# Modulated transformer block with gated FFNs, delta-rule scans and attention

A Trainium2 kernel in Tile, and a series of changes to it. Each change is traced through the code, then its result is given.

The kernel applies a gated FFN to the `x` and `ctx` tokens, then delta-rule scans with attention, then a second gated FFN. For most matrix products each fp32 operand is split into a high and a low part, and TensorE sums three products of the parts in PSUM; ScalarE and VectorE evacuate, normalise and gate the sums. The generator `ada_gen` computes the modulation columns of sections 2 to 8 in small steps between other work, eight steps to a section, and sends the gate rows to DRAM tiles in `gates`, from which later DMAs broadcast them over the partitions. Tiles of one tag share a fixed number of slots, and semaphores derived from tracked reads and writes order the engines and the DMAs. `tc.issue_after` adds ordering edges on one engine where the schedule needs them.

## The inputs

The reference program's inputs, by name, type and shape:

~~~text
x: float32 [1, 512, 1024]
c: float32 [1, 1024]
ctx: float32 [1, 256, 1024]
c_ctx: float32 [1024]
w_ada: float32 [1, 1024, 9216]
b_ada: float32 [1, 9216]
ln_g: float32 [1, 3, 1024]
ln_b: float32 [1, 3, 1024]
ffn1_w_in: float32 [1, 1024, 5632]
ffn1_w_out: float32 [1, 2816, 1024]
w_in: float32 [1, 1024, 5648]
na_rpb: float32 [1, 8, 15, 31]
gdn_conv_w: float32 [1, 5, 1536]
gdn_a_log: float32 [1, 2, 4]
gdn_dt_bias: float32 [1, 2, 4]
gdn_norm_w: float32 [1, 128]
w_pa: float32 [1, 512, 1024]
w_pb: float32 [1, 512, 1024]
w_o: float32 [1, 1024, 1024]
ffn2_w_in: float32 [1, 1024, 5632]
ffn2_w_out: float32 [1, 2816, 1024]
~~~

## The kernel

This version passes the check below. Parts that the changes do not touch are left out, as marked.

~~~python
from contextlib import nullcontext
import math
from contextlib import ExitStack
import numpy as np
import concourse.bass as bass
import concourse.tile as tile
from concourse import mybir
F32 = mybir.dt.float32
F32R = mybir.dt.float32r
AF = mybir.ActivationFunctionType
ALU = mybir.AluOpType
AX = mybir.AxisListType.X
PSUM = bass.MemoryType.PSUM
DRAM = bass.MemoryType.DRAM
P = 128
D = 1024
KT = D // P
NX = 512
NCT = 256
NF = 22
HF = NF // 2
EPS = 1e-6
ALPHA = 2.0 ** 0.25
NEG = -1.0e30
NA_C0 = (0, 8, 24, 32)
FWD_CH = (0, 1, 2, 3, 4, 5)
BWD_CH = (1, 0, 5, 4, 3, 2)
MSTR = P * P + P
C_MF = 0
C_MB = 128
C_U = 256
C_L = 384
C_SL = 512
C_SF = 640
C_N = 768
SEC = {"qa": 0, "ka": 512, "va": 1024, "q": 1536, "k": 2048, "v": 2560, "z": 3072, "ab": 3584, "ga": 3600, "gb": 4624}
def _win_index():
    tiles, idx = [], {}
    for name, n in (("k", 4), ("v", 4), ("q", 4), ("va", 4), ("ka", 4), ("qa", 4), ("z", 4), ("ga", 8), ("gb", 8)):
        for m in range(n):
            idx[(name, m)] = len(tiles)
            tiles.append(SEC[name] + m * P)
    return tiles, idx
WIN_COLS, WIN_IDX = _win_index()
def body(ctx, tc, I, out, dbg=None):
    nc = tc.nc
    V, S, G, T = nc.vector, nc.scalar, nc.gpsimd, nc.tensor
    dbg = dbg or {}
    def pool(name, side="left", space=None):
        kw = dict(name=name, bufs=1, reuse_waits="tile")
        if space is not None:
            kw["space"] = space
        else:
            kw["side"] = side
        g = tc.tile_pool(**kw)
        st = ExitStack()
        p = st.enter_context(g)
        return p, st.close
    uid = [0]
    def tl(p, shape, tag, bufs=1, dt=F32):
        uid[0] += 1
        return p.tile(list(shape), dt, name=f"{tag}_{uid[0]}", tag=tag, bufs=bufs)
    def tt(e, o, a, b, op):
        e.tensor_tensor(o, a, b, op)
# ... lines 65 to 67 left out
    dp, close_dp = pool("dp", space=DRAM)
    ident_t = tl(cp, [P, P], "ident")
    ident = ident_t[:]
    one_row = tl(cp, [1, P], "one_row")
    G.memset(one_row[:], 1.0)
# ... lines 73 to 76 left out
    bcol = tl(cp, [P, 72], "bcol")
    colx = tl(cp, [P, 72], "colx")
    colc = tl(cp, [P, 72], "colc")
    marks = {}
    def rsqrt_eps(sp, src, n, scale=None, eng=G):
        ve = tl(sp, [P, n], f"ve{n}", 4)
        if scale is None:
            marks["ve"] = eng.tensor_scalar(ve[:], src, EPS, None, op0=ALU.add).ins
        else:
            G.tensor_scalar(ve[:], src, scale, EPS, op0=ALU.mult, op1=ALU.add)
        rs = tl(sp, [P, n], f"rs{n}", 4)
        G.tensor_tensor(rs[:], ve[:], mhalf[:, 0:n], ALU.pow)
        return rs
    def ln_stats(sp, src):
        st = tl(sp, [P, 2, 6], "bst", 4)
        V.bn_stats(st[:, 0, :], src[:, 0:512])
        V.bn_stats(st[:, 1, :], src[:, 512:1024])
        mv = tl(sp, [P, 2], "bmv", 4)
        V.bn_aggr(mv[:], st[:])
        return mv, rsqrt_eps(sp, mv[:, 1:2], 1, eng=V)
    def ln_norm(sp, dst, src, act=False, eng=V):
        mv, rs = ln_stats(sp, src)
        if act:
            nb = tl(sp, [P, 1], "nb", 4)
            marks["nb"] = V.tensor_scalar(nb[:], mv[:, 0:1], rs[:, 0:1], -1.0, op0=ALU.mult, op1=ALU.mult).ins
            marks["y"] = S.activation(dst, src[:], AF.Identity, bias=nb[:, 0:1], scale=rs[:, 0:1]).ins
        else:
            eng.tensor_scalar(dst, src[:], mv[:, 0:1], rs[:, 0:1], op0=ALU.subtract, op1=ALU.mult)
    def split(src, hi, lo, behind=()):
        with tc.issue_after(behind[0]) if behind and behind[0] else nullcontext():
            S.copy(hi, src)
        with tc.issue_after(behind[1]) if behind else nullcontext():
            V.tensor_tensor(lo, src, hi.bitcast(F32), ALU.subtract)
    def to_u(tp, pp, xn, uh, ul, c0, scale, shift, tag="u32", behind=()):
        u32 = tl(tp, [P, KT, P], tag)
        for hb in range(2):
            ps = tl(pp, [P, 4, P], "ps", 8)
            for q in range(4):
                k = hb * 4 + q
                T.transpose(ps[:, q, :], xn[:, k * P:(k + 1) * P], ident)
            for q in range(4):
                k = hb * 4 + q
                S.activation(u32[:, k, :], ps[:, q, :], AF.Identity, bias=shift[:, k:k + 1], scale=scale[:, k:k + 1])
            ks = slice(hb * 4, hb * 4 + 4)
            split(u32[:, ks], uh[:, ks, c0:c0 + P], ul[:, ks, c0:c0 + P], behind)
        return u32
    class Stream:
        def __init__(self, wp, srcs, bufs, ahead):
            self.wp, self.srcs, self.bufs, self.ahead = wp, list(srcs), bufs, ahead
            self.q, self.i, self.extra, self.raw, self.behind = [], 0, {}, None, {}
        def fill(self, n):
            while len(self.q) < n and self.i < len(self.srcs):
                src, p, bufs, rp, rb = self.srcs[self.i], self.wp, self.bufs, self.wp, self.bufs
                if isinstance(src, tuple):
                    if src[1] not in self.extra:
                        return
                    p, bufs, rp, rb = self.extra[src[1]]
                    src = src[0]
                c = src.shape[-1]
                raw = self.raw() if self.raw else tl(rp, [P, D], "wr", rb)
                nc.sync.dma_start(raw[:, 0:c], src)
                hi = tl(p, [P, D], "wh", bufs, F32R)
                lo = tl(p, [P, D], "wl", bufs, F32R)
                split(raw[:, 0:c], hi[:, 0:c], lo[:, 0:c], self.behind.get(self.i, ()))
                self.q.append((hi, lo))
                self.i += 1
        def get(self, ahead=None):
            self.fill((self.ahead if ahead is None else ahead) + 1)
            return self.q.pop(0)
    def mm3(ps, wh, wl, uh, ul, nk=KT):
        for k in range(nk):
            mm3k(ps, wh, wl, uh, ul, k, nk)
    def mm3k(ps, wh, wl, uh, ul, k, nk=KT):
        a, b = wh[:, k * P:k * P + P], wl[:, k * P:k * P + P]
        T.matmul(ps, a, uh[:, k, :], start=(k == 0), stop=False)
        T.matmul(ps, a, ul[:, k, :], start=False, stop=False)
        marks["mm"] = T.matmul(ps, b, uh[:, k, :], start=False, stop=(k == nk - 1)).ins
    def down(pp, ws, hs, ntt, kl, pre=(), between=None, after=None, pieces=0, post=(), n=None):
        banks = [[tl(pp, [P, 512], "ps", 8) for _ in range(2)] for _ in range(ntt)]
        done = [0] * ntt
        def one(i, t, wh, wl, cols=((0, 0, 512), (1, 0, 512)), first=None, last=None):
            hh, hl = hs[i]
            if first is None:
                first, last = done[t] == 0, done[t] == nk - 1
                done[t] += 1
            sl = slice(t * P, (t + 1) * P)
            for j, (a, b) in enumerate(((hh, wh), (hh, wl), (hl, wh))):
                for d, c0, c1 in cols:
                    T.matmul(banks[t][d][:, c0:c1], a[:, sl], b[:, d * 512 + c0:d * 512 + c1], start=first and j == 0, stop=last and j == 2)
        nk = n or len(hs)
        n = nk - len(pre) - len(post)
        for j, (i, w) in enumerate(list(pre) + [(i, None) for i in range(n - kl)]):
            w = w or ws.get()
            for t in range(ntt):
                one(i, t, *w)
            if between:
                between(j)
        tail = list(post)
        if kl:
            ws.fill(kl)
            tail = [(i, ws.get(0)) for i in range(n - kl, n)] + tail
        if tail:
            for t in range(ntt):
                if pieces and t == ntt - 1:
                    n = 1024 // pieces
                    for c in range(0, 1024, n):
                        for j, (i, w) in enumerate(tail):
                            one(i, t, *w, ((c // 512, c % 512, c % 512 + n),), False, j == len(tail) - 1)
                    continue
                for j, (i, w) in enumerate(tail):
                    one(i, t, *w)
                    if after:
                        after(t, j, banks[t])
        return banks, tail
    def to_row(sp, cols, row):
        t = tl(sp, [P, KT], "row")
        S.activation(t[:], cols, AF.Copy, scale=0.5)
        nc.sync.dma_start(row.rearrange("k p -> p k"), t[:])
    def bcast_row(dst, row):
        nc.sync.dma_start(dst[:], row.rearrange("k p -> (k p)")[None].broadcast_to([P, D]))
    def load_ln(p, i):
        g = tl(p, [P, D], "lng")
        b = tl(p, [P, D], "lnb")
        nc.sync.dma_start(g[:], I["ln_g"][i:i + 1, :].broadcast_to([P, D]))
        nc.sync.dma_start(b[:], I["ln_b"][i:i + 1, :].broadcast_to([P, D]))
        return g, b
    def post_ln(sp, t, g, b):
        mv, rs = ln_stats(sp, t)
        V.scalar_tensor_tensor(t[:], t[:], mv[:, 0:1], g[:], op0=ALU.subtract, op1=ALU.mult)
        marks["x2"] = V.scalar_tensor_tensor(t[:], t[:], rs[:, 0:1], b[:], op0=ALU.mult, op1=ALU.add).ins
    def ffn_unit(tp, pp, A, B, uh, ul, n, hh, hl):
        pa = tl(pp, [P, n], "ps", 8)
        pb = tl(pp, [P, n], "ps", 8)
        mm3(pa[:], A[0], A[1], uh, ul)
        mm3(pb[:], B[0], B[1], uh, ul)
        glu(tp, pa, pb, n, hh, hl)
    gated_by = [None]
    def glu(tp, pa, pb, n, hh, hl):
        s = tl(tp, [P, NX], "fs", 2)
        S.activation(s[:, 0:n], pa[:], AF.Silu)
        gated_by[0] = V.tensor_tensor(s[:, 0:n], s[:, 0:n], pb[:], ALU.mult).ins
        split(s[:, 0:n], hh[:, 0:n], hl[:, 0:n])
    def dot_cols(tp, raw, crow, col, c):
        pr = tl(tp, [P, D], "adap")
        V.scalar_tensor_tensor(pr[:], raw[:], 1.0, crow, op0=ALU.mult, op1=ALU.mult, accum_out=col[:, c:c + 1])
    def spread_crow(pp, r, w):
        ps = [tl(pp, [P, 512], "ps", PSB[0]) for _ in range(2)]
        for d in range(2):
            T.matmul(ps[d][:], one_row[:], r[0:1, w, d * 512:(d + 1) * 512], start=True, stop=True)
        for d in range(2):
            S.activation(r[:, w, d * 512:(d + 1) * 512], ps[d][:], AF.Silu)
    def ada_gen(tps, raw_of, crow):
        for sec in range(2, 9):
            which = [(0, colx)] + ([(1, colc)] if sec < 5 else [])
            sl = slice(sec * 8, sec * 8 + 8)
            for k in range(KT):
                raw = raw_of[0]()
                nc.sync.dma_start(raw[:], I["w_adaT"][sec * KT + k])
                for w, col in which:
                    dot_cols(tps[0], raw, crow[:, w], col, sec * 8 + k)
                if k < KT - 1:
                    yield
            for w, col in which:
                V.scalar_tensor_tensor(col[:, sl], col[:, sl], float(sec % 3 == 1), bcol[:, sl], op0=ALU.add, op1=ALU.add)
                if (w, sec) in gates:
                    to_row(tps[0], col[:, sl], gates[(w, sec)])
            yield
    def secs(col, s):
        return col[:, s * 8:s * 8 + 8]
    wp, close_wp = pool("w")
    WB = 2
    wx, close_wx = pool("w1x")
    cr, close_cr = pool("cr1")
    crow = tl(cr, [P, 2, D], "crow")
    N1 = 8
    N2 = NF - N1
    CX = 384
    L0, L1, K0, K1 = slice(0, CX), slice(CX, 2 * CX), slice(0, 4), slice(4, 8)
# ... lines 255 to 258 left out
    tl(up, [P, 48], "gap2")
    row_tile = lambda dt: tl(up, [P, 2, CX], "ur", 14, dt)
    ur = dict((k, row_tile(F32)) for j in range(4) for k in (j, j + 4))
    uxh, uxl = uh[:, :, 0:NX], ul[:, :, 0:NX]
    uch, ucl = uh[:, :, NX:], ul[:, :, NX:]
    tp, close_tp = pool("t1")
    hxp, close_hxp = pool("hx1", "right")
    st0, close_st0 = pool("st0", "right")
    raws = [0]
    def raw1():
        raws[0] += 1
        k = raws[0] % 5
        return tl(tp, [P, D], "wr") if k == 0 else tl(tp, [P, D], "ra", 2) if k > 2 else tl(wp, [P, D], "wr", WB)
    def rows(w, ks):
        return [w[k * P:(k + 1) * P, :] for k in ks]
    def tok_src(kind, t):
        return I["x" if kind == "x" else "ctx"][t * P:(t + 1) * P, :]
    xn = {"x": [], "c": []}
    def modulate_k(pp, kind, k):
        w, col, c0, n = (0, colx, 0, NX) if kind == "x" else (1, colc, NX, NCT)
        for sec in range(2):
            raw = raw1()
            nc.sync.dma_start(raw[:], I["w_adaT"][sec * KT + k])
            dot_cols(tp, raw, crow[:, w], col, sec * 8 + k)
        for sec in range(2):
            s = sec * 8 + k
            V.scalar_tensor_tensor(col[:, s:s + 1], col[:, s:s + 1], float(sec), bcol[:, s:s + 1], op0=ALU.add, op1=ALU.add)
        ps = tl(pp, [P, n], "ps", PSB[0])
        for t, x_t in enumerate(xn[kind]):
            T.transpose(ps[:, t * P:(t + 1) * P], x_t[:, k * P:(k + 1) * P], ident)
        u32 = ur[k][:].rearrange("p a n -> p (a n)")[:, c0:c0 + n]
        S.activation(u32, ps[:], AF.Identity, bias=col[:, k:k + 1], scale=col[:, 8 + k:9 + k])
        split(u32, uh[:, k, c0:c0 + n], ul[:, k, c0:c0 + n])
    def order1():
        t = lambda fs: [I["up1"][2 * f + j] for f in fs for j in range(2)]
        dn = lambda a, b: rows(I["dn1"], range(a, b))
        o = t(range(F0, N1)) + t(range(N1)) + dn(0, N1) + dn(0, N1 - 2)
        return [(w, "x") if j % 3 == 1 else w for j, w in enumerate(o)]
    def h_x():
        h = tl(hxp, [P, 2, NX], "hx", N1, F32R)
        return h[:, 0], h[:, 1]
    def h_c():
        h = tl(hcp, [P, 2, NCT], "hc", N1, F32R)
        return h[:, 0], h[:, 1]
    F0, KC, KL1, KL2 = 3, 2, 6, 6
    ADA2 = (2,) * 13 + (0,)
    ADA3 = (3, 3, 3, 2, 2, 2, 2, 2)
    PSB = [2]
    pp0, close_pp0 = pool("pp0", space=PSUM)
    nc.scalar.dma_start(crow[0:1], I["c_row"])
    for t in range(4):
        x_t = tl(st0, [P, D], f"x{t}")[:]
        (nc.scalar if t % 2 else nc.sync).dma_start(x_t, tok_src("x", t))
        xn["x"].append(x_t)
    nc.scalar.dma_start(ident, I["ident"])
    spread_crow(pp0, crow, 0)
    for x_t in xn["x"]:
        ln_norm(tp, x_t, x_t, act=True)
    nc.sync.dma_start(bcol[:], I["b_col"])
    w0, acc0 = [], []
    raw0 = [tl(tp, [P, 3, 512], "s")[:].rearrange("p a n -> p (a n)")[:, 0:D], tl(hxp, [P, 2, NX], "hx", N1, F32R)[:].rearrange("p a n -> p (a n)").bitcast(F32)]
    def start_f(f):
        for j in range(2):
            raw = raw0[j]
            nc.sync.dma_start(raw, I["up1"][2 * f + j])
            if 2 * f + j < 3:
                hi, lo = [(tl(wp, [P, D], n, WB, F32R) if 2 * f + j < 2 else tl(wx, [P, D], n, 1, F32R))[:] for n in ("wh", "wl")]
            else:
                hi, lo = [tl(hxp, [P, 2, NX], "hx", N1, F32R)[:].rearrange("p a n -> p (a n)") for _ in range(2)]
            split(raw, hi, lo)
            w0.append((hi, lo))
            acc0.append(tl(pp0, [P, NX], "acc", 2 * F0))
    def start_mm(i, k):
        (wh, wl), ps, sl = w0[i], acc0[i][:], slice(k * P, (k + 1) * P)
        T.matmul(ps, wh[:, sl], uxh[:, k, :], start=(k == 0), stop=False)
        T.matmul(ps, wh[:, sl], uxl[:, k, :], start=False, stop=False)
        T.matmul(ps, wl[:, sl], uxh[:, k, :], start=False, stop=(k == KT - 1))
    for k in range(KT):
        modulate_k(pp0, "x", k)
        if k < F0:
            start_f(k)
        for i in range(len(w0)):
            for kk in range(0 if k < F0 and i >= 2 * k else k, k + 1):
                start_mm(i, kk)
    hx, hc = [], []
    for f in range(F0):
        hx.append(h_x())
        glu(tp, acc0[2 * f], acc0[2 * f + 1], NX, *hx[-1])
    close_pp0()
    PSB[0] = 8
    pp, close_pp = pool("pp1", space=PSUM)
    ws = Stream(wp, order1(), WB, 1)
    ws.raw = raw1
    ws.extra["x"] = (wx, 1, None, 0)
    spread_crow(pp, crow, 1)
    for t in range(2):
        raw = raw1()
        nc.sync.dma_start(raw[:], tok_src("c", t))
        xn["c"].append(tl(st0, [P, D], f"x{t}")[:])
        ln_norm(tp, xn["c"][t], raw, act=True)
    gates = {k: tl(dp, [8, P], "gate")[:] for k in ((0, 2), (1, 2), (0, 5), (0, 8))}
    ada_tp, ada_raw = [tp], [raw1]
    ada = ada_gen(ada_tp, ada_raw, crow)
    def ada_step(n=1):
        for _ in range(n):
            next(ada, None)
    for f in range(F0, N1):
        hx.append(h_x())
        ffn_unit(tp, pp, ws.get(), ws.get(), uxh, uxl, NX, *hx[-1])
        for k in range(KC * (f - F0), min(KC * (f - F0 + 1), KT)):
            modulate_k(pp, "c", k)
    ada_step()
    trow = {}
    def sums(k):
        a, b, c, d = ur[k][:, 0], ur[k][:, 1], ur[k + 4][:, 0], ur[k + 4][:, 1]
        for o, i0, i1 in ((a, b, a), (b, d, b), (d, d, a), (c, c, d)):
            V.tensor_tensor(o, i0, i1, ALU.subtract)
        split(b, uh[:, k, L1], ul[:, k, L1])
        for i, t in ((5, a), (6, d), (4, c)):
            trow[i, k] = r = row_tile(F32R)
            split(t, r[:, 0], r[:, 1])
    close_st0()
    hcp, close_hcp = pool("hc1", "right")
    for f in range(N1):
        hc.append(h_c())
        ffn_unit(tp, pp, ws.get(), ws.get(), uch, ucl, NCT, *hc[-1])
        ada_step(1 - f % 2)
    accd = tl(dp, [6, P, D], "accd")
    def t_sums(j):
        if j < 4:
            sums(j)
        ada_step()
        if j == 3:
            load_g(0)
    class Seven:
        def __init__(self, f):
            self.f, self.w = f, {}
            self.ra, self.rb = tl(tp, [P, D], "ra", 2), tl(wp, [P, D], "wr", WB)
            nc.sync.dma_start(self.ra[:], I["up1"][2 * f])
            nc.sync.dma_start(self.rb[:], I["up1"][2 * f + 1])
        def keep(self, src, hi, lo, ns):
            split(src, hi, lo)
            for j, n in enumerate(ns):
                c = slice(512 * j, 512 * j + 512)
                self.w[n] = hi[:, c], lo[:, c]
        def prep_a(self):
            self.keep(self.ra[:], tl(wx, [P, D], "wh", 1, F32R)[:], tl(wx, [P, D], "wl", 1, F32R)[:], (1, 2))
        def prep_s(self):
            s, rb = sraw[0], self.rb
            V.tensor_tensor(s[:, 0:512], rb[:, 0:512], rb[:, 512:], ALU.add)
            V.tensor_tensor(s[:, 512:D], s[:, 0:512], self.ra[:, 0:512], ALU.subtract)
            self.keep(s[:, 0:D], tl(wp, [P, D], "wh", WB, F32R)[:], tl(wp, [P, D], "wl", WB, F32R)[:], (5, 6))
        def prep_3(self):
            s = sraw[0]
            V.tensor_tensor(s[:, D:], self.ra[:, 512:], s[:, 512:D], ALU.subtract)
            self.keep(s[:, D:], tl(tp, [P, 512], "fs", 2, F32R)[:], tl(tp, [P, 512], "fs", 2, F32R)[:], (3,))
        def prep_b(self):
            ra, rb = self.ra, self.rb
            V.tensor_tensor(rb[:, 0:512], ra[:, 0:512], rb[:, 0:512], ALU.subtract)
            self.keep(rb[:], tl(wp, [P, D], "wh", WB, F32R)[:], tl(wp, [P, D], "wl", WB, F32R)[:], (7, 4))
        def product(self, i):
            ps = tl(pp, [P, CX], "ps", 8)
            wh, wl = self.w[i]
            for k, (mh, ml) in enumerate(moved[i]):
                a, b = wh[:, k * P:(k + 1) * P], wl[:, k * P:(k + 1) * P]
                T.matmul(ps[:], a, mh, start=k == 0, stop=False)
                T.matmul(ps[:], a, ml, start=False, stop=False)
                T.matmul(ps[:], b, mh, start=False, stop=k == 3)
            return ps[:]
        def run(self, r):
            c1, c2 = parts[self.f % 2]
            c11, c12, c21, c22 = c1[:, 0], c1[:, 1], c2[:, 0], c2[:, 1]
            p = self.product(1)
            S.copy(c11, p)
            p2 = self.product(2)
            if r:
                r.prep_a()
            p5 = self.product(5)
            S.copy(c22, p5)
            V.tensor_tensor(c21, c11, self.product(6), ALU.add)
            V.tensor_tensor(c11, c11, p2, ALU.add)
            V.tensor_tensor(c12, c21, c22, ALU.add)
            if r:
                r.prep_s()
            V.tensor_tensor(c12, c12, self.product(3), ALU.add)
            S.activation(c1[:], c1[:], AF.Silu)
            if r:
                r.prep_3()
            V.tensor_tensor(c21, c21, self.product(7), ALU.add)
            V.tensor_tensor(c22, c21, c22, ALU.add)
            V.tensor_tensor(c21, c21, self.product(4), ALU.add)
            V.tensor_tensor(c1[:], c1[:], c2[:], ALU.mult)
            nc.gpsimd.dma_start(hd[self.f - N1].rearrange("p (a n) -> p a n", a=2), c1[:])
            if r:
                r.prep_b()
    sraw = [tl(tp, [P, 3, 512], "s")[:].rearrange("p a n -> p (a n)")]
    g = []
    def load_g(w):
        g[:] = [tl(tp, [P, 512], "fs", 2) for _ in range(2)]
        row = gates[(w, 2)].rearrange("k p -> (k p)")[None]
        for d in range(2):
            nc.sync.dma_start(g[d][:], row[:, d * 512:(d + 1) * 512].broadcast_to([P, 512]))
    for kind, n, hs in (("x", 4, hx), ("c", 2, hc)):
        if kind == "c":
            load_g(1)
        banks, tail = down(pp, ws, hs, n, 2 if kind == "x" else 0, tail if kind == "c" else (), between=t_sums if kind == "x" else None)
        if kind == "c":
            fs = [Seven(N1), Seven(N1 + 1)]
            fs[0].prep_a()
            fs[0].prep_s()
        for t in range(n):
            xr = tl(hxp, [P, 2, NX], "hx", N1, F32R)[:].rearrange("p a n -> p (a n)").bitcast(F32)
            nc.sync.dma_start(xr, tok_src(kind, t))
            tmp = tl(tp, [P, D], "adap")
            for d in range(2):
                sl = slice(d * 512, (d + 1) * 512)
                V.tensor_tensor(tmp[:, sl], banks[t][d][:], g[d][:], ALU.mult)
                V.scalar_tensor_tensor(xr[:, sl], xr[:, sl], ALPHA, tmp[:, sl], op0=ALU.mult, op1=ALU.add)
            nc.gpsimd.dma_start(accd[t + 4 * (kind == "c")], xr)
    close_hcp()
    close_hxp()
    NHX = 9
# ... lines 481 to 485 left out
    moved = {i: [(whole[i][0][:, k], whole[i][1][:, k]) if i in whole else (trow[i, k][:, 0], trow[i, k][:, 1]) for k in range(4)] for i in range(1, 8)}
    raws2 = [0]
    def raw2():
        raws2[0] += 1
        return tl(tp, [P, D], "wr") if raws2[0] % 2 else tl(sgp, [P, D], "wr")
    ada_raw[0] = raw2
    fs[0].prep_3()
    fs[0].prep_b()
    for f in range(N2):
        fs[f].run(fs[f + 1] if f + 1 < N2 else None)
        if f + 2 < N2:
            fs.append(Seven(N1 + f + 2))
        ada_step(ADA2[f])
    close_sg()
    close_tp()
    close_up()
    accp, close_accp = pool("acc1")
    accx = [tl(accp, [P, D], f"ax{t}") for t in range(4)]
    for t in range(4):
        nc.gpsimd.dma_start(accx[t][:], accd[t])
    hcp, close_hcp = pool("hc1")
    lp, close_lp = pool("l1")
    gx = tl(lp, [P, D], "g")
    bcast_row(gx, gates[(0, 2)])
    x1d = tl(dp, [4, P, D], "x1d")
    def evac1(p, banks, acc, out, g):
        for d in range(2):
            sl = slice(d * 512, (d + 1) * 512)
            h = tl(p, [P, 512], "h1", 2)
            V.tensor_tensor(h[:], banks[d][:], g[:, sl], ALU.mult)
            V.tensor_tensor(out[:, sl], h[:], acc[:, sl], ALU.add)
    def finish1(p, kind, t, h):
        post_ln(p, h, lng, lnb)
        if f"x1{kind}" in dbg:
            nc.sync.dma_start(dbg[f"x1{kind}"][t * P:(t + 1) * P, :], h[:])
        y = tl(p, [P, D], "y1", 2)
        ln_norm(p, y[:], h, act=True)
        if kind == "x":
            nc.scalar.dma_start(x1d[t], h[:])
        return y
    def u2(p, pp, kind, t, y):
        uh, ul, col = (uxh, uxl, colx) if kind == "x" else (uch, ucl, colc)
        to_u(p, pp, y, uh, ul, t * P, secs(col, 4), secs(col, 3))
    wp2, close_wp2 = pool("w1b")
    NT = 4
# ... lines 531 to 534 left out
    ws.extra = {"x": (wx, 1, wp, WB), "tail": (wp2, NT, wp, WB)}
    hx, hc = [], []
    def h_load(t, src):
        nc.sync.dma_start(t[:, 1].bitcast(F32), src)
        split(t[:, 1].bitcast(F32), t[:, 0], t[:, 1])
        return t[:, 0], t[:, 1]
    def h_split(n):
        while len(hx) < min(n, N2):
            hx.append(h_load(tl(hxp, [P, 2, NX], "hx", NHX, F32R), hd[len(hx), :, 0:NX]))
    def h_split_c(n):
        while len(hc) < min(n, N2):
            hc.append(h_load(tl(hcp, [P, 2, NCT], "hc", N2, F32R), hd[len(hc), :, NX:]))
    def h_next(j):
        h_split(j + 7)
        h_split_c(2 * j + 2)
        ada_step(ADA3[j])
    ad, close_ad = pool("ada1")
    ada_tp[0], ada_raw[0] = ad, lambda: tl(ad, [P, D], "wr", 2)
    h_split(4)
    bx, tail = down(pp, ws, hx, 4, KL1, between=h_next, n=N2)
    h_split_c(N2)
    for _ in ada:
        pass
    close_ad()
    close_hxp()
    ux, close_ux = pool("u2x", "right")
    uc, close_uc = pool("u2c", "right")
    fc, close_fc = pool("fc", "right")
    uxh = tl(ux, [P, KT, NX], "uxh", 1, F32R)
    uxl = tl(ux, [P, KT, NX], "uxl", 1, F32R)
    uch = tl(uc, [P, KT, NCT], "uch", 1, F32R)
    ucl = tl(uc, [P, KT, NCT], "ucl", 1, F32R)
    tl(uc, [P, 16], "gap")
    lng, lnb = load_ln(fc, 0)
    for t in range(4):
        evac1(lp, bx[t], accx[t], accx[t], gx)
    gc = tl(lp, [P, D], "g")
    bcast_row(gc, gates[(1, 2)])
    x1c = [tl(fc, [P, D], f"x1c{t}") for t in range(2)]
    for t in range(2):
        nc.gpsimd.dma_start(x1c[t][:], accd[4 + t])
    def between(j):
        if j in FIN1:
            t = FIN1.index(j)
            u2(fc, pp, "x", t, finish1(fc, "x", t, accx[t]))
    def after(t, j, banks):
        if j == NT - 1:
            evac1(lp, banks, x1c[t], x1c[t], gc)
    FIN1 = (0, 2, 5, 8)
    down(pp, ws, hc, 2, 0, tail[:-NT], between, after, post=tail[-NT:], n=N2)
    order = [("z", m) for m in range(4)]
    for h in range(4):
        order += [("ab", 0)] * (h == 2) + [("q", h), ("k", h), ("v", h), ("ka", h), ("va", h)]
    FILLS = [(n, 0) for n in ("qa", "ka", "va")] + [(n, m) for m in range(8) for n in ("ga", "gb")]
    FILLS += [(n, m) for m in range(1, 4) for n in ("qa", "ka", "va")]
    order += FILLS
    order += [(n, m) for n in ("pb", "pa") for m in range(8)]
    src = [I["wab"] if n == "ab" else I["w" + n][m] if n in ("pa", "pb") else I["win"][WIN_IDX[(n, m)]] for n, m in order]
    ws2 = Stream(wp, [(w, "a") if j < 24 and j % 3 == 2 else w for j, w in enumerate(src)], WB, 2)
    ws2.fill(2)
    close_wp2()
    close_lp()
    close_hcp()
    close_accp()
    close_cr()
    close_wx()
    pm, PMB = pp, ["ps", 8]
    kcd = tl(dp, [4, P, NCT], "kcd")
    vcd = tl(dp, [4, P, 2, P], "vcd")
    obd = tl(dp, [4, P, NX], "obd")
    zd, qad, kad, vad = [tl(dp, [4, P, NX], n) for n in ("zd", "qad", "kad", "vad")]
    gcd = tl(dp, [48, P], "gcd")[:]
    gad = tl(dp, [8, P, NX], "gad")
    gbd = tl(dp, [8, P, NX], "gbd")
    ws = ws2
    names = iter(order)
    def win_w(name, m):
        assert next(names) == (name, m)
        return ws.get()
    def win_x(w, halves=1):
        px = tl(pm, [P, NX], *PMB)
        n = NX // halves
        for i in range(halves):
            mm3(px[:, i * n:(i + 1) * n], w[0], w[1], uxh[:, :, i * n:(i + 1) * n], uxl[:, :, i * n:(i + 1) * n])
        return px
    def win_c(w):
        pc = tl(pm, [P, NCT], *PMB)
        mm3(pc[:], w[0], w[1], uch, ucl)
        return pc
    def fill_spill(p, name, m, dst, parts=1):
# ... lines 625 to 631 left out
        if name == "qa":
            S.activation(t[:].rearrange("p (b r c) -> p r b c", b=4, c=16), px[:].rearrange("p (r b c) -> p r b c", b=4, c=16), AF.Copy, scale=0.125)
        elif name in ("ka", "va"):
            S.copy(t[:], px[:])
        else:
            S.activation(t[:], px[:], AF.Tanh, scale=0.5)
        if name == "z":
            V.scalar_tensor_tensor(t[:], t[:], 1.0, px[:], op0=ALU.add, op1=ALU.mult)
# ... lines 640 to 658 left out
    ga_, close_ga = pool("ga")
    sums = tl(ga_, [P, C_N - C_U], "sums")
    nc.sync.dma_start(sums[:], I["cst"][:, C_U:C_N])
    dtb = tl(ga_, [P, 8], "dtb")
    nc.sync.dma_start(dtb[:], I["dt_bias"].broadcast_to([P, 8]))
# ... lines 664 to 669 left out
    NR = 3
# ... lines 671 to 674 left out
    def decay():
# ... lines 676 to 683 left out
        for d, ch in enumerate((FWD_CH, BWD_CH)):
            for s in range(6):
                T.transpose(ps[:, d, s, :], abT[0:16, ch[s] * P:(ch[s] + 1) * P], ident[0:16, 0:16])
        ta = tl(ga_, [P, 2, 6, 4], "ta")
        for d in range(2):
            S.activation(beta[:, d], ps[:, d, :, 8 + 4 * d:12 + 4 * d], AF.Exp, scale=-1.0)
            V.tensor_tensor(ta[:, d], ps[:, d, :, 4 * d:4 * d + 4], dtb[:, None, 4 * d:4 * d + 4].to_broadcast([P, 6, 4]), ALU.add)
        V.tensor_scalar(beta[:], beta[:], 1.0, None, op0=ALU.add)
# ... lines 692 to 716 left out
        for d, c in enumerate((C_U, C_L)):
            T.matmul(ps[:, d, :], sums[:, c - C_U:c - C_U + P], ta[:, d].rearrange("p s h -> p (s h)"), start=True, stop=True)
        V.tensor_copy(gcum[:].rearrange(fl), ps[:])
        pt = tl(pg, [48, P], "pg", 5)
        T.transpose(pt[:], gcum[:].rearrange("p d s h -> p (d s h)"), ident)
        row = tl(ga_, [48, P], "row")
        S.copy(row[:], pt[:])
        nc.sync.dma_start(gcd, row[:])
# ... lines 725 to 733 left out
    def conv(px, pc, j):
        C = tl(ga_, [P, 772], "convc", 2)
        R = convr[cvn[0] % NR]
# ... lines 737 to 745 left out
        return C
    def to_tok(C, lo, n):
        ps = tl(pg, [P, n, P], "pg", 5)
        for t in range(n):
            T.transpose(ps[:, t, :], C[:, lo + t * P:lo + (t + 1) * P], ident)
        return ps
    def l2n(ps, dst, n):
        sq = tl(ga_, [P, 4, P], "sq", 2)
        S.activation(sq[:, 0:n], ps[:], AF.Square)
        ss = tl(ga_, [P, 4], "ss", 2)
        V.tensor_reduce(ss[:, 0:n], sq[:, 0:n], AX, ALU.add)
        rs = rsqrt_eps(ga_, ss[:, 0:n], n)
        V.tensor_tensor(dst, ps[:], rs[:, :, None].to_broadcast([P, n, P]), ALU.mult)
    def rot(kn, dst):
        t1 = tl(ga_, [P, 4, P], "t1")
        t2 = tl(ga_, [P, 4, P], "t2")
        V.tensor_tensor(t1[:], kn[:], rope[:, 0], ALU.mult)
        kv = kn[:].rearrange("p t (a h f) -> p (t a) h f", a=2, h=2)
        sv = rope[:, 1].rearrange("p t (a h f) -> p (t a) h f", a=2, h=2)
        tv = t2[:].rearrange("p t (a h f) -> p (t a) h f", a=2, h=2)
        V.tensor_tensor(tv[:, :, 0], kv[:, :, 1], sv[:, :, 0], ALU.mult)
        V.tensor_tensor(tv[:, :, 1], kv[:, :, 0], sv[:, :, 1], ALU.mult)
        G.tensor_tensor(dst, t1[:], t2[:], ALU.add)
    def unit_k(h):
        w = win_w("k", h)
        C = conv(win_x(w), win_c(w), 4 + h)
# ... lines 772 to 784 left out
    def unit_v(h):
        w = win_w("v", h)
        C = conv(win_x(w), win_c(w), 8 + h)
        yield
        for c0, lo, n in ((0, 0, 2), (2, 260, 4)):
            ps = to_tok(C, lo, n)
            S.copy(vtok[h][:, c0:c0 + n], ps[:])
    def unit_q(h):
        C = conv(win_x(win_w("q", h)), None, h)
# ... lines 794 to 803 left out
    def unit_kc(m):
        pc = win_c(win_w("ka", m))
        c = tl(ga_, [P, NCT], "vsc", 2)
        S.copy(c[:], pc[:])
        nc.sync.dma_start(kcd[m], c[:])
        yield
# ... lines 810 to 856 left out
    RATE = {"g": (2, 3.9, 0.7), "i": (1.5, 0, 0), "s": (0.7, 0.9, 0.5)}
    NBT, NAT, NT6, NTT = 8, 8, 1, 2
    last = [None]
    def mm(*a, **k):
        last[0] = T.matmul(*a, **k).ins
    def mt(*a):
        last[0] = T.transpose(*a).ins
    def fill_steps():
        dst = {"qa": qad, "ka": kad, "va": vad, "ga": gad, "gb": gbd}
        for n, m in FILLS:
            for _ in fill_spill(spool[0], n, m, dst[n], FS):
                done[0] += 1
                yield
    fills, due = fill_steps(), [0.0]
    def turn(kind, i):
        due[0] += RATE[kind][i]
        while due[0] >= 1:
            due[0] -= 1
            with tc.issue_after(last[0]):
                next(fills, None)
    def mats_of(s):
        return [(0, FWD_CH[s], 0), (0, FWD_CH[s], 1), (1, BWD_CH[s], 0), (1, BWD_CH[s], 1)]
# ... lines 879 to 922 left out
    def base_inverse(bd, rd):
        L = tl(gb_, [P, 32, 32], "L")
# ... lines 925 to 951 left out
    def inverse(bi, st, rd, Bts):
# ... lines 953 to 974 left out
        Y = tl(gq, [P, 4, 32], "Y2", 2)
# ... lines 976 to 1011 left out
    def bc4(t, s, p):
        return t[:, :, s, 2 * p:2 * p + 2, None].to_broadcast([P, 2, 2, P])
    def v4(t):
        return t.rearrange("p (d i) c -> p d i c", d=2)
# ... lines 1016 to 1090 left out
    def grams(bi):
        bd = tl(dp, [16 * MSTR], f"bd{bi}")[:]
        rds[bi] = tl(dp, [64, 1024], f"rd{bi}")[:]
        for j in (0, 2, 1, 3) if bi == 0 else range(4):
            res[(bi, j)] = gram(j % 2, 2 * bi + j // 2, bd, 2 * (j % 2) + j // 2)
        return base_inverse(bd, rds[bi])
    def step(gen, n=8):
        for _ in range(n):
            next(gen, None)
    def inv_of(bi, st):
        inv[(bi, 2 * st)], inv[(bi, 2 * st + 1)] = inverse(bi, st, rds[bi], [res[(bi, 2 * st + p)][0] for p in range(2)])
    def scan_of(bi, j):
        p = j % 2
        Sst[p] = scan_step(p, 2 * bi + j // 2, inv[(bi, j)], res[(bi, j)][1], Sst[p])
# ... lines 1105 to 1171 left out
    def att_values(w):
        wf = w[:].rearrange("p b r c -> p b (r c)")
        vw = tl(na_, [P, 4, 2, P], "vw", 2)
        for hb in range(2):
            ps = tl(pg, [P, 4, P], "pt", 2)
            for q in range(4):
                b, kt = hb * 2 + q // 2, q % 2
                T.transpose(ps[:, q, :], wf[:, b, kt * P:(kt + 1) * P], ident)
            V.tensor_copy(vw[:, hb * 2:hb * 2 + 2].rearrange("p b k c -> p (b k) c"), ps[:])
        return vw
# ... lines 1182 to 1239 left out
    def gated(name, gd, m, oh, ol):
        wh, wl = win_w(name, m)
        gt = tl(np_, [P, NX], "gt", 2)
        nc.sync.dma_start(gt[:], gd[m])
        ps = tl(pm, [P, NX], *PMB)
        mm3(ps[:], wh, wl, oh, ol, 4)
        return gt, ps
    pbs = iter(range(8))
    SLOTS = ((1, 0), (1, 1), (1, 3), (2, 1), (2, 3), (3, 0), (3, 2), (3, 3))
    def between(m, b, scores):
        if m == 3:
            wso.fill(b + 1)
        if (m, b) in SLOTS:
            with tc.issue_after(scores):
                j = next(pbs)
                gt, ps = gated("pb", gbd, j, obh, obl)
                V.scalar_tensor_tensor(yb[:, j], gt[:], 1.0, ps[:], op0=ALU.add, op1=ALU.mult)
# ... lines 1257 to 1275 left out
    NH = 4
# ... lines 1277 to 1316 left out
    def u3(t, y):
        u32s[t] = to_u(lp if t < 3 else lp2, pp, y, uxh, uxl, t * P, secs(colx, 7), secs(colx, 6),
                       behind=(None, norms[3]["ve"]) if t == 2 else ())
# ... lines 1320 to 1333 left out
    def after(t, j, banks):
        if j == KT - 1:
            ys.append(finish2(t, banks))
            norms.append(dict(marks))
        if t > 1 and j == JU:
            u3(t - 2, ys[t - 2])
    JU, FU = 2, (1, 3)
# ... lines 1341 to 1356 left out
    def h2(p, n):
        hs.append((tl(p, [P, NX], "hh", n, F32R), tl(p, [P, NX], "hl", n, F32R)))
        return hs[-1]
# ... lines 1360 to 1377 left out
    def blocks(f):
# ... lines 1379 to 1393 left out
        S_ = lambda j: (sh[:, j], sl[:, j])
        H_ = lambda h, l, j: (h[:, 512 * j:512 * j + 512], l[:, 512 * j:512 * j + 512])
# ... lines 1396 to 1399 left out
    def product(w, i, ps):
        (wh, wl), (uh, ul) = w[i], moved[i]
        for k in range(4):
            a, b = wh[:, k * P:(k + 1) * P], wl[:, k * P:(k + 1) * P]
            T.matmul(ps[:], a, uh[:, k], start=k == 0, stop=False)
            T.matmul(ps[:], a, ul[:, k], start=False, stop=False)
            T.matmul(ps[:], b, uh[:, k], start=False, stop=k == 3)
# ... lines 1407 to 1409 left out
        def made(i):
            ps = tl(pp, [P, 256], "ps", 8)
            product(w, i, ps)
            return ps[:]
# ... lines 1414 to 1427 left out
    def whole():
        if not hc:
            c = tl(wb, [P, D], "wh" if len(hs) // 2 % 2 else "wl", 4)
            hc.extend((c[:, 0:NX], c[:, NX:]))
        hs.append(hc.pop(0))
        return hs[-1]
    def plain(f):
        w = []
        for j, (rp, rn, p, n) in enumerate(((wp, "wr", wp, ("wh", "wl")), (sw, "rb", sw, ("bh", "bl")))):
            raw = tl(rp, [P, D], rn, 2)
            nc.sync.dma_start(raw[:], I["up2"][2 * f + j])
            w.append([tl(p, [P, D], x, 2, F32R) for x in n])
            split(raw[:], *[x[:] for x in w[-1]])
        return w
    def eight(w):
        pa, pb = tl(pp, [P, NX], "ps", 8), tl(pp, [P, NX], "ps", 8)
        mm3(pa[:], *w[0], uxh, uxl)
        mm3(pb[:], *w[1], uxh, uxl)
        s = tl(tp, [P, 2 * NX], "sn", 2)
        S.activation(s[:, 0:NX], pa[:], AF.Silu)
        V.tensor_tensor(whole(), s[:, 0:NX], pb[:], ALU.mult)
# ... lines 1449 to 1469 left out
    def between(j):
        for h in raw[2 * j:2 * j + 2]:
            split(h, *[t[:] for t in h2(hd, 13)])
    PIECES = 2
# ... lines 1474 to 1505 left out
def _consts():
    i = np.arange(P)
    c = np.zeros((P, C_N), np.float32)
    c[:, C_U:C_U + P] = i[:, None] <= i[None, :]
    c[:, C_L:C_L + P] = i[:, None] >= i[None, :]
    c[:, C_MF:C_MF + P] = np.where(i[:, None] <= i[None, :], 0.0, NEG)
    c[:, C_MB:C_MB + P] = np.where(i[:, None] >= i[None, :], 0.0, NEG)
    c[P - 1, C_SL:C_SL + P] = 1.0
    c[0, C_SF:C_SF + P] = 1.0
    return c
def _rope():
    f = (10000.0 ** (-np.arange(32, dtype=np.float32) / np.float32(32))).astype(np.float32)
    t = np.arange(NX)
    pos = np.stack([t // 64, t % 64], -1).astype(np.float32)
    ang = (pos[:, :, None] * f).astype(np.float32)
    cos, sin = np.cos(ang), np.sin(ang)
    C = np.stack([cos, cos], 2).reshape(NX, P)
    Sg = np.stack([-sin, sin], 2).reshape(NX, P)
    r = np.stack([C, Sg]).astype(np.float32)
    return np.ascontiguousarray(r.reshape(2, 4, P, P).transpose(2, 0, 1, 3))
def _mtiles(w):
    K, N = w.shape
    return w.reshape(K // P, P, N // P, P).transpose(2, 1, 0, 3).reshape(N // P, P, K)
# ... lines 1529 to 1572 left out
def kernel(**inputs):
# ... lines 1574 to 1577 left out
    for name, a in layout(inputs).items():
        arrays[f"in_{name}_dram"] = a
        I[name] = nc.dram_tensor(f"in_{name}_dram", a.shape, mybir.dt.from_np(a.dtype), kind="ExternalInput").ap()
    out = nc.dram_tensor("out_0_dram", (NX, D), F32, kind="ExternalOutput").ap()
# ... lines 1582 to 1587 left out
~~~

## The check

Each version is built for the chip and then run in the instruction-level simulator with its race detector on. The run must end, and the outputs must be finite and agree with the reference within bounds. A version can fail by a data race (a PSUM bank conflict among them), a semaphore race, a deadlock, NaN or inf, wrong values, a read of memory that it has not written, or a refusal by the build. The simulator fills memory that was never written with NaN and refuses most reads of bytes that still belong to an earlier tile. Tile gives a tile its slot at its first write; tiles of one tag take their slots in the order in which the code first writes them, while other ready work may be reordered; a deadlock over slots is found when the kernel is built.

## Change 1, to the kernel above

~~~diff
--- before.py
+++ after.py
@@ -106,7 +106,7 @@
         with tc.issue_after(behind[0]) if behind and behind[0] else nullcontext():
             S.copy(hi, src)
         with tc.issue_after(behind[1]) if behind else nullcontext():
-            V.tensor_tensor(lo, src, hi.bitcast(F32), ALU.subtract)
+            marks["lo"] = V.tensor_tensor(lo, src, hi.bitcast(F32), ALU.subtract).ins
     def to_u(tp, pp, xn, uh, ul, c0, scale, shift, tag="u32", behind=()):
         u32 = tl(tp, [P, KT, P], tag)
         for hb in range(2):
@@ -188,10 +188,11 @@
                     if after:
                         after(t, j, banks[t])
         return banks, tail
-    def to_row(sp, cols, row):
-        t = tl(sp, [P, KT], "row")
-        S.activation(t[:], cols, AF.Copy, scale=0.5)
-        nc.sync.dma_start(row.rearrange("k p -> p k"), t[:])
+    def to_row(t, pp, cols, row):
+        ps = tl(pp, [8, P], "ps", 8)
+        T.transpose(ps[:], cols, ident)
+        S.activation(t, ps[:], AF.Copy, scale=0.5)
+        nc.sync.dma_start(row, t)
     def bcast_row(dst, row):
         nc.sync.dma_start(dst[:], row.rearrange("k p -> (k p)")[None].broadcast_to([P, D]))
     def load_ln(p, i):
@@ -232,14 +233,15 @@
             for k in range(KT):
                 raw = raw_of[0]()
                 nc.sync.dma_start(raw[:], I["w_adaT"][sec * KT + k])
-                for w, col in which:
-                    dot_cols(tps[0], raw, crow[:, w], col, sec * 8 + k)
+                with tc.issue_after(marks["dot"]):
+                    for w, col in which:
+                        dot_cols(tps[0], raw, crow[:, w], col, sec * 8 + k)
                 if k < KT - 1:
                     yield
             for w, col in which:
                 V.scalar_tensor_tensor(col[:, sl], col[:, sl], float(sec % 3 == 1), bcol[:, sl], op0=ALU.add, op1=ALU.add)
                 if (w, sec) in gates:
-                    to_row(tps[0], col[:, sl], gates[(w, sec)])
+                    rows_due.append((col[:, sl], gates[(w, sec)]))
             yield
     def secs(col, s):
         return col[:, s * 8:s * 8 + 8]
@@ -301,8 +303,8 @@
         h = tl(hcp, [P, 2, NCT], "hc", N1, F32R)
         return h[:, 0], h[:, 1]
     F0, KC, KL1, KL2 = 3, 2, 6, 6
-    ADA2 = (2,) * 13 + (0,)
-    ADA3 = (3, 3, 3, 2, 2, 2, 2, 2)
+    ADA2 = (2,) * 10 + (1, 1, 1, 0)
+    ADA3 = (3, 3, 3, 3, 3, 3, 2, 2)
     PSB = [2]
     pp0, close_pp0 = pool("pp0", space=PSUM)
     nc.scalar.dma_start(crow[0:1], I["c_row"])
@@ -357,9 +359,13 @@
         xn["c"].append(tl(st0, [P, D], f"x{t}")[:])
         ln_norm(tp, xn["c"][t], raw, act=True)
     gates = {k: tl(dp, [8, P], "gate")[:] for k in ((0, 2), (1, 2), (0, 5), (0, 8))}
-    ada_tp, ada_raw = [tp], [raw1]
+    ada_tp, ada_raw, rows_due = [tp], [raw1], []
     ada = ada_gen(ada_tp, ada_raw, crow)
-    def ada_step(n=1):
+    def rows_out(p, tag, bufs):
+        while rows_due:
+            to_row(tl(p, [P, 512], tag, bufs)[0:8, 0:P], pp, *rows_due.pop(0))
+    def ada_step(n=1, behind="lo"):
+        marks["dot"] = marks[behind]
         for _ in range(n):
             next(ada, None)
     for f in range(F0, N1):
@@ -367,7 +373,7 @@
         ffn_unit(tp, pp, ws.get(), ws.get(), uxh, uxl, NX, *hx[-1])
         for k in range(KC * (f - F0), min(KC * (f - F0 + 1), KT)):
             modulate_k(pp, "c", k)
-    ada_step()
+    ada_step(2)
     trow = {}
     def sums(k):
         a, b, c, d = ur[k][:, 0], ur[k][:, 1], ur[k + 4][:, 0], ur[k + 4][:, 1]
@@ -382,13 +388,15 @@
     for f in range(N1):
         hc.append(h_c())
         ffn_unit(tp, pp, ws.get(), ws.get(), uch, ucl, NCT, *hc[-1])
-        ada_step(1 - f % 2)
+        ada_step(f < 6)
+    rows_out(tp, "fs", 2)
     accd = tl(dp, [6, P, D], "accd")
     def t_sums(j):
         if j < 4:
-            sums(j)
+            with tc.issue_after(marks["lo"]):
+                sums(j)
         ada_step()
-        if j == 3:
+        if j == 0:
             load_g(0)
     class Seven:
         def __init__(self, f):
@@ -447,7 +455,7 @@
             V.tensor_tensor(c21, c21, self.product(7), ALU.add)
             V.tensor_tensor(c22, c21, c22, ALU.add)
             V.tensor_tensor(c21, c21, self.product(4), ALU.add)
-            V.tensor_tensor(c1[:], c1[:], c2[:], ALU.mult)
+            marks["h"] = V.tensor_tensor(c1[:], c1[:], c2[:], ALU.mult).ins
             nc.gpsimd.dma_start(hd[self.f - N1].rearrange("p (a n) -> p a n", a=2), c1[:])
             if r:
                 r.prep_b()
~~~

Gate rows are now transposed on TensorE and queued in `rows_due` for `rows_out`, the `ada` dots and `sums` issue behind marked instructions, and the `ada` step counts and `load_g(0)` move. Two things are to be checked: whether every `issue_after` mark precedes the work queued behind it without a cycle, and whether every row queued in `rows_due` reaches its `gates` tile before that tile is read.

`split` sets `marks["lo"]` at each VectorE subtraction, and `ada_step` copies `marks[behind]`, by default that mark, into `marks["dot"]`. The splits of `ffn_unit` are traced before `ada_step(2)`, and `t_sums` evaluates `tc.issue_after(marks["lo"])` before `sums(j)` makes its own splits. Each edge runs from an earlier VectorE instruction to a later one, so the marks close no cycle.

A section of `ada_gen` takes 8 steps. `ada_step(2)` and six `ada_step(f < 6)` make 8, so `rows_out(tp, "fs", 2)` drains `(0, 2)` and `(1, 2)` before `load_g(0)`. Six steps of `t_sums` and nine entries of `ADA2` reach 32, where section 5 appends its row; section 8 appends at 56, inside `h_next`.

`rows_out` is new in this diff and has one call, ahead of both appends, so `to_row` never runs for these two. `gates[(0, 5)]`, gate of the sublayer that `u2` modulates with sections 3 and 4, is read back, in lines left out, as unwritten, NaN-filled DRAM. `gates[(0, 8)]` is unwritten too, but belongs to the later sublayer of `u3`.

Verdict: it produces NaN or inf.

Result: the version produced NaN or inf.

~~~text
NonfiniteError: gate_132_562 has 131072 nan elements, 100%
~~~

## Change 2, to the kernel above

~~~diff
--- before.py
+++ after.py
@@ -188,10 +188,12 @@
                     if after:
                         after(t, j, banks[t])
         return banks, tail
-    def to_row(sp, cols, row):
-        t = tl(sp, [P, KT], "row")
-        S.activation(t[:], cols, AF.Copy, scale=0.5)
-        nc.sync.dma_start(row.rearrange("k p -> p k"), t[:])
+    def to_row(sp, pp, cols, row):
+        ps = tl(pp, [8, P], "ps", 8)
+        T.transpose(ps[:], cols, ident)
+        t = tl(sp, [P, D], "adap")[0:8, 0:P]
+        S.activation(t, ps[:], AF.Copy, scale=0.5)
+        nc.sync.dma_start(row, t)
     def bcast_row(dst, row):
         nc.sync.dma_start(dst[:], row.rearrange("k p -> (k p)")[None].broadcast_to([P, D]))
     def load_ln(p, i):
@@ -239,7 +241,7 @@
             for w, col in which:
                 V.scalar_tensor_tensor(col[:, sl], col[:, sl], float(sec % 3 == 1), bcol[:, sl], op0=ALU.add, op1=ALU.add)
                 if (w, sec) in gates:
-                    to_row(tps[0], col[:, sl], gates[(w, sec)])
+                    rows_due.append((w, sec))
             yield
     def secs(col, s):
         return col[:, s * 8:s * 8 + 8]
@@ -301,8 +303,7 @@
         h = tl(hcp, [P, 2, NCT], "hc", N1, F32R)
         return h[:, 0], h[:, 1]
     F0, KC, KL1, KL2 = 3, 2, 6, 6
-    ADA2 = (2,) * 13 + (0,)
-    ADA3 = (3, 3, 3, 2, 2, 2, 2, 2)
+    ADA2 = (2, 2, 2, 2, 3, 3, 3, 4, 4, 4, 4, 4, 5, 0)
     PSB = [2]
     pp0, close_pp0 = pool("pp0", space=PSUM)
     nc.scalar.dma_start(crow[0:1], I["c_row"])
@@ -357,17 +358,22 @@
         xn["c"].append(tl(st0, [P, D], f"x{t}")[:])
         ln_norm(tp, xn["c"][t], raw, act=True)
     gates = {k: tl(dp, [8, P], "gate")[:] for k in ((0, 2), (1, 2), (0, 5), (0, 8))}
-    ada_tp, ada_raw = [tp], [raw1]
+    ada_tp, ada_raw, rows_due = [tp], [raw1], []
     ada = ada_gen(ada_tp, ada_raw, crow)
     def ada_step(n=1):
         for _ in range(n):
             next(ada, None)
+    def rows_out(pp):
+        while rows_due:
+            w, sec = rows_due.pop(0)
+            to_row(ada_tp[0], pp, secs((colx, colc)[w], sec), gates[(w, sec)])
     for f in range(F0, N1):
         hx.append(h_x())
         ffn_unit(tp, pp, ws.get(), ws.get(), uxh, uxl, NX, *hx[-1])
         for k in range(KC * (f - F0), min(KC * (f - F0 + 1), KT)):
             modulate_k(pp, "c", k)
-    ada_step()
+        if f < F0 + 2:
+            ada_step()
     trow = {}
     def sums(k):
         a, b, c, d = ur[k][:, 0], ur[k][:, 1], ur[k + 4][:, 0], ur[k + 4][:, 1]
@@ -382,14 +388,13 @@
     for f in range(N1):
         hc.append(h_c())
         ffn_unit(tp, pp, ws.get(), ws.get(), uch, ucl, NCT, *hc[-1])
-        ada_step(1 - f % 2)
+        ada_step(f < 6)
+    rows_out(pp)
     accd = tl(dp, [6, P, D], "accd")
     def t_sums(j):
         if j < 4:
             sums(j)
         ada_step()
-        if j == 3:
-            load_g(0)
     class Seven:
         def __init__(self, f):
             self.f, self.w = f, {}
@@ -452,15 +457,11 @@
             if r:
                 r.prep_b()
     sraw = [tl(tp, [P, 3, 512], "s")[:].rearrange("p a n -> p (a n)")]
-    g = []
-    def load_g(w):
-        g[:] = [tl(tp, [P, 512], "fs", 2) for _ in range(2)]
-        row = gates[(w, 2)].rearrange("k p -> (k p)")[None]
+    for kind, n, hs in (("x", 4, hx), ("c", 2, hc)):
+        g = [tl(tp, [P, 512], "fs", 2) for _ in range(2)]
+        row = gates[(kind == "c", 2)].rearrange("k p -> (k p)")[None]
         for d in range(2):
             nc.sync.dma_start(g[d][:], row[:, d * 512:(d + 1) * 512].broadcast_to([P, 512]))
-    for kind, n, hs in (("x", 4, hx), ("c", 2, hc)):
-        if kind == "c":
-            load_g(1)
         banks, tail = down(pp, ws, hs, n, 2 if kind == "x" else 0, tail if kind == "c" else (), between=t_sums if kind == "x" else None)
         if kind == "c":
             fs = [Seven(N1), Seven(N1 + 1)]
@@ -496,9 +497,13 @@
         if f + 2 < N2:
             fs.append(Seven(N1 + f + 2))
         ada_step(ADA2[f])
+    for _ in ada:
+        pass
+    rows_out(pp)
     close_sg()
     close_tp()
     close_up()
+    close_cr()
     accp, close_accp = pool("acc1")
     accx = [tl(accp, [P, D], f"ax{t}") for t in range(4)]
     for t in range(4):
@@ -547,15 +552,9 @@
     def h_next(j):
         h_split(j + 7)
         h_split_c(2 * j + 2)
-        ada_step(ADA3[j])
-    ad, close_ad = pool("ada1")
-    ada_tp[0], ada_raw[0] = ad, lambda: tl(ad, [P, D], "wr", 2)
     h_split(4)
     bx, tail = down(pp, ws, hx, 4, KL1, between=h_next, n=N2)
     h_split_c(N2)
-    for _ in ada:
-        pass
-    close_ad()
     close_hxp()
     ux, close_ux = pool("u2x", "right")
     uc, close_uc = pool("u2c", "right")
@@ -596,7 +595,6 @@
     close_lp()
     close_hcp()
     close_accp()
-    close_cr()
     close_wx()
     pm, PMB = pp, ["ps", 8]
     kcd = tl(dp, [4, P, NCT], "kcd")
~~~

Gate rows go through a TensorE transpose and `rows_due`, all `ada` work moves ahead of `close_tp`, `close_cr` moves earlier, and `g` is loaded before each `down`. Two things are to be checked: whether section 2 is complete when the first `rows_out` runs, so that `g` reads written `gates`, and whether no reader of `crow` remains once `close_cr` frees its pool.

`ada_gen` yields eight times per section, and its eighth step adds `bcol` and appends the section's rows. `if f < F0 + 2:` gives 2 steps, at `f` 3 and 4, and `ada_step(f < 6)` gives 6. These 8 steps complete section 2, so the first `rows_out(pp)` finds `(0, 2)` and `(1, 2)` and sends each through a transpose, a ScalarE copy and a DMA into its tile. The loads of `g` come later in the code, so the tracked dependence makes them wait for that DMA's completion; the Trainium skill's DMA page says that a shared queue alone would not order the two.

Apart from the early `spread_crow`, `crow` is read by `dot_cols`, called in `modulate_k` and `ada_gen`. The `modulate_k` calls end with `KC` = 2 in each of four `f`. `ada_gen` has 7 sections, 56 steps: 8, then 6 in `t_sums`, then 42 from `ADA2`. `for _ in ada:` exhausts it before `close_cr()`, and the diff deletes `ada_step(ADA3[j])` and the old drain. The second `rows_out(pp)` writes sections 5 and 8 while `tp` is still open.

Verdict: it passes the check.

Result: the version passed the check.

## Change 3, to the kernel above

~~~diff
--- before.py
+++ after.py
@@ -106,7 +106,7 @@
         with tc.issue_after(behind[0]) if behind and behind[0] else nullcontext():
             S.copy(hi, src)
         with tc.issue_after(behind[1]) if behind else nullcontext():
-            V.tensor_tensor(lo, src, hi.bitcast(F32), ALU.subtract)
+            marks["lo"] = V.tensor_tensor(lo, src, hi.bitcast(F32), ALU.subtract).ins
     def to_u(tp, pp, xn, uh, ul, c0, scale, shift, tag="u32", behind=()):
         u32 = tl(tp, [P, KT, P], tag)
         for hb in range(2):
@@ -188,10 +188,11 @@
                     if after:
                         after(t, j, banks[t])
         return banks, tail
-    def to_row(sp, cols, row):
-        t = tl(sp, [P, KT], "row")
-        S.activation(t[:], cols, AF.Copy, scale=0.5)
-        nc.sync.dma_start(row.rearrange("k p -> p k"), t[:])
+    def to_row(t, pp, cols, row):
+        ps = tl(pp, [8, P], "ps", 8)
+        T.transpose(ps[:], cols, ident)
+        S.activation(t, ps[:], AF.Copy, scale=0.5)
+        nc.sync.dma_start(row, t)
     def bcast_row(dst, row):
         nc.sync.dma_start(dst[:], row.rearrange("k p -> (k p)")[None].broadcast_to([P, D]))
     def load_ln(p, i):
@@ -232,14 +233,15 @@
             for k in range(KT):
                 raw = raw_of[0]()
                 nc.sync.dma_start(raw[:], I["w_adaT"][sec * KT + k])
-                for w, col in which:
-                    dot_cols(tps[0], raw, crow[:, w], col, sec * 8 + k)
+                with tc.issue_after(marks["dot"]):
+                    for w, col in which:
+                        dot_cols(tps[0], raw, crow[:, w], col, sec * 8 + k)
                 if k < KT - 1:
                     yield
             for w, col in which:
                 V.scalar_tensor_tensor(col[:, sl], col[:, sl], float(sec % 3 == 1), bcol[:, sl], op0=ALU.add, op1=ALU.add)
                 if (w, sec) in gates:
-                    to_row(tps[0], col[:, sl], gates[(w, sec)])
+                    rows_due.append((col[:, sl], gates[(w, sec)]))
             yield
     def secs(col, s):
         return col[:, s * 8:s * 8 + 8]
@@ -301,8 +303,8 @@
         h = tl(hcp, [P, 2, NCT], "hc", N1, F32R)
         return h[:, 0], h[:, 1]
     F0, KC, KL1, KL2 = 3, 2, 6, 6
-    ADA2 = (2,) * 13 + (0,)
-    ADA3 = (3, 3, 3, 2, 2, 2, 2, 2)
+    ADA2 = (2,) * 10 + (1, 1, 1, 0)
+    ADA3 = (3, 3, 3, 3, 3, 3, 2, 2)
     PSB = [2]
     pp0, close_pp0 = pool("pp0", space=PSUM)
     nc.scalar.dma_start(crow[0:1], I["c_row"])
@@ -357,9 +359,13 @@
         xn["c"].append(tl(st0, [P, D], f"x{t}")[:])
         ln_norm(tp, xn["c"][t], raw, act=True)
     gates = {k: tl(dp, [8, P], "gate")[:] for k in ((0, 2), (1, 2), (0, 5), (0, 8))}
-    ada_tp, ada_raw = [tp], [raw1]
+    ada_tp, ada_raw, rows_due = [tp], [raw1], []
     ada = ada_gen(ada_tp, ada_raw, crow)
-    def ada_step(n=1):
+    def rows_out(p, tag, bufs):
+        while rows_due:
+            to_row(tl(p, [P, 512], tag, bufs)[0:8, 0:P], pp, *rows_due.pop(0))
+    def ada_step(n=1, behind="lo"):
+        marks["dot"] = marks[behind]
         for _ in range(n):
             next(ada, None)
     for f in range(F0, N1):
@@ -367,7 +373,7 @@
         ffn_unit(tp, pp, ws.get(), ws.get(), uxh, uxl, NX, *hx[-1])
         for k in range(KC * (f - F0), min(KC * (f - F0 + 1), KT)):
             modulate_k(pp, "c", k)
-    ada_step()
+    ada_step(2)
     trow = {}
     def sums(k):
         a, b, c, d = ur[k][:, 0], ur[k][:, 1], ur[k + 4][:, 0], ur[k + 4][:, 1]
@@ -382,13 +388,15 @@
     for f in range(N1):
         hc.append(h_c())
         ffn_unit(tp, pp, ws.get(), ws.get(), uch, ucl, NCT, *hc[-1])
-        ada_step(1 - f % 2)
+        ada_step(f < 6)
+    rows_out(tp, "fs", 2)
     accd = tl(dp, [6, P, D], "accd")
     def t_sums(j):
         if j < 4:
-            sums(j)
+            with tc.issue_after(marks["lo"]):
+                sums(j)
         ada_step()
-        if j == 3:
+        if j == 0:
             load_g(0)
     class Seven:
         def __init__(self, f):
@@ -447,7 +455,7 @@
             V.tensor_tensor(c21, c21, self.product(7), ALU.add)
             V.tensor_tensor(c22, c21, c22, ALU.add)
             V.tensor_tensor(c21, c21, self.product(4), ALU.add)
-            V.tensor_tensor(c1[:], c1[:], c2[:], ALU.mult)
+            marks["h"] = V.tensor_tensor(c1[:], c1[:], c2[:], ALU.mult).ins
             nc.gpsimd.dma_start(hd[self.f - N1].rearrange("p (a n) -> p a n", a=2), c1[:])
             if r:
                 r.prep_b()
@@ -495,7 +503,7 @@
         fs[f].run(fs[f + 1] if f + 1 < N2 else None)
         if f + 2 < N2:
             fs.append(Seven(N1 + f + 2))
-        ada_step(ADA2[f])
+        ada_step(ADA2[f], "h")
     close_sg()
     close_tp()
     close_up()
@@ -568,6 +576,7 @@
     lng, lnb = load_ln(fc, 0)
     for t in range(4):
         evac1(lp, bx[t], accx[t], accx[t], gx)
+    rows_out(lp, "h1", 2)
     gc = tl(lp, [P, D], "g")
     bcast_row(gc, gates[(1, 2)])
     x1c = [tl(fc, [P, D], f"x1c{t}") for t in range(2)]
~~~

Gate rows are transposed on TensorE and written by two `rows_out` calls, while `ada` dots issue behind `marks["lo"]` or `marks["h"]` with new step counts. Two things are to be checked: whether all four `gates` rows are written before their first reads, and whether the second `rows_out` can get its `ps` and `h1` slots given the banks `bx` and the `evac1` tiles.

A section takes 8 steps. `ada_step(2)` and six `ada_step(f < 6)` finish section 2, and `rows_out(tp, "fs", 2)` writes `(0, 2)` and `(1, 2)` before `load_g(0)`, `load_g(1)` and the `bcast_row` calls for `gx` and `gc` read them. Section 5 appends at step 32: 14 after `t_sums`, plus nine entries of `ADA2`. `ADA2` ends at 37, and section 8 appends at 56, in `h_next(6)`. The second `rows_out` therefore drains both. Section 5 gates the sublayer that `u2` opens and section 8 that of `u3`; `u2` first runs in the `between` of the following `down`, so both rows are written ahead of need.

`bx` holds 4 × 2 = 8 `ps` tiles, all 8 slots, and the four `evac1` calls before `rows_out(lp, "h1", 2)` read every one. Those reads need `accx`, `gx` and `h1`, none of which comes from the transposes of this second `rows_out`, so slots come free. `h1` has two slots, and each `evac1` tile dies at the addition right after its product. `marks["h"]` is set in `run`, before `ada_step(ADA2[f], "h")`, so that edge points forward, as the `marks["lo"]` edges do.

Verdict: it passes the check.

Result: the version passed the check.

## Change 4, on top of change 2

~~~diff
--- before.py
+++ after.py
@@ -388,8 +388,7 @@
     for f in range(N1):
         hc.append(h_c())
         ffn_unit(tp, pp, ws.get(), ws.get(), uch, ucl, NCT, *hc[-1])
-        ada_step(f < 6)
-    rows_out(pp)
+        ada_step(1 - f % 2)
     accd = tl(dp, [6, P, D], "accd")
     def t_sums(j):
         if j < 4:
~~~

The `ada` steps in the `hc` loop go from six to four, on even `f` only, and the `rows_out(pp)` after that loop is removed. Two things are to be checked: whether `gates[(0, 2)]` and `gates[(1, 2)]` are written before the loads of `g` read them, and whether the remaining `ada` steps still finish every section before `close_cr`.

`to_row` is the writer of the `gates` tiles, and it is called from `rows_out`, which `ada_gen` feeds through `rows_due`. In the version it starts from, `rows_out(pp)` stands after the `hc` loop and again after the `N2` loop; only the second call stays. Steps before the first `g` are now 2 from `if f < F0 + 2:` and 4 from `ada_step(1 - f % 2)`, so 6 of the 8 that section 2 needs.

For "x" the loop loads `g` from `gates[(kind == "c", 2)]`, which is `gates[(0, 2)]`, before its `down`. No row is even queued then: step 8 comes in `t_sums(1)`, inside that `down`. The later write by `rows_out` follows the load in the code, so it is ordered behind it. The DMA reads DRAM that nothing has written, which is NaN. The load of `gates[(1, 2)]` for "c" has the same fault, but is met after the "x" pass.

The second place holds: 6, 6 and 42 make 54 steps, and `for _ in ada:` runs the other two before `close_cr()`.

Verdict: it produces NaN or inf.

Result: the version produced NaN or inf.

~~~text
NonfiniteError: gate_130_560 has 65536 nan elements, 100%
~~~

## Change 5, on top of change 2

~~~diff
--- before.py
+++ after.py
@@ -395,6 +395,8 @@
         if j < 4:
             sums(j)
         ada_step()
+        if j == 3:
+            load_g(0)
     class Seven:
         def __init__(self, f):
             self.f, self.w = f, {}
@@ -457,11 +459,15 @@
             if r:
                 r.prep_b()
     sraw = [tl(tp, [P, 3, 512], "s")[:].rearrange("p a n -> p (a n)")]
-    for kind, n, hs in (("x", 4, hx), ("c", 2, hc)):
-        g = [tl(tp, [P, 512], "fs", 2) for _ in range(2)]
-        row = gates[(kind == "c", 2)].rearrange("k p -> (k p)")[None]
+    g = []
+    def load_g(w):
+        g[:] = [tl(tp, [P, 512], "fs", 2) for _ in range(2)]
+        row = gates[(w, 2)].rearrange("k p -> (k p)")[None]
         for d in range(2):
             nc.sync.dma_start(g[d][:], row[:, d * 512:(d + 1) * 512].broadcast_to([P, 512]))
+    for kind, n, hs in (("x", 4, hx), ("c", 2, hc)):
+        if kind == "c":
+            load_g(1)
         banks, tail = down(pp, ws, hs, n, 2 if kind == "x" else 0, tail if kind == "c" else (), between=t_sums if kind == "x" else None)
         if kind == "c":
             fs = [Seven(N1), Seven(N1 + 1)]
~~~

The loads of `g` move back into `load_g`, called for "x" inside `t_sums` at `j == 3` and for "c" before its `down`. Two things are to be checked: whether both gate rows are already written to `gates` when each `load_g` reads them, and whether the two `fs` slots held by the "x" tiles of `g` can be released before `load_g(1)` needs them.

In the version it starts from, 2 steps at `f` 3 and 4 and 6 steps of `ada_step(f < 6)` make the 8 steps of section 2. `rows_out(pp)` then writes `gates[(0, 2)]` and `gates[(1, 2)]` before the "x" `down` begins. That `down` has 8 units with `kl` = 2, so it calls `between` for `j` 0 to 5, and `t_sums(3)` reaches `load_g(0)`. `load_g` and `g` are bound above the loop that starts `down`. Both loads come after both writes in the code, and the tracked dependence on each DRAM tile makes them wait for its DMA.

Tag `fs` has two slots. The last `glu` tiles of the `hc` loop are read by their own `split`, so `load_g(0)` can take both slots at `j == 3`. The "x" tiles of `g` are last read by the products into `tmp` at `t` = 3. Those products need the finished banks and `g`, and nothing from the "c" pass. `load_g(1)` stands after that loop and, for its slots, waits only for those reads. `g[:] =` replaces the list contents, so "c" multiplies by its own row. `prep_3` takes `fs` only after the "c" evacuation.

Verdict: it passes the check.

Result: the version passed the check.
